# A change to a kernel

A Trainium2 kernel in Tile. Each change is traced through the code before it is run; then its result is given, and at the end why.

## The inputs

From the reference program:

~~~python
D_MODEL = 1024
BATCH = 1
SEQ = 1024
DEPTH = 2
DEC_BATCH = 1
DEC_SEQ = 32
PAST_LEN = 512
CHUNK = 64
Q_BLOCK = 128
MLA_HEADS = 4
MLA_NOPE = 64
MLA_ROPE = 32
MLA_V = 64
MLA_Q_LORA = 384
MLA_KV_LORA = 256
ROPE_THETA = 10000.0
GDN_HEADS = 4
GDN_DK = 128
GDN_DV = 128
CONV_W = 4
FOX_HEADS = 4
FOX_HD = 64
FOX_BIAS_INIT = 3.0
N_MEM = 256
MEM_HEADS = 4
MEM_HD = 128
D_FF = 4 * D_MODEL
ALPHA = (2 * DEPTH) ** 0.25
BETA = (8 * DEPTH) ** -0.25
LN_EPS = 1e-5
RMS_EPS = 1e-6
GDN_QK = GDN_HEADS * GDN_DK
GDN_V = GDN_HEADS * GDN_DV
GDN_CONV_DIM = 2 * GDN_QK + GDN_V
FOX_W = FOX_HEADS * FOX_HD
MLA_W = MLA_HEADS * MLA_V
MIX_WIDTH = MLA_W + GDN_V + FOX_W
MEM_W = MEM_HEADS * MEM_HD
IN_SPLITS = (MLA_Q_LORA, MLA_KV_LORA + MLA_ROPE, GDN_QK, GDN_QK, GDN_V, GDN_V, GDN_HEADS, GDN_HEADS,
             FOX_W, FOX_W, FOX_W, FOX_HEADS)
IN_DIM = sum(IN_SPLITS)
kernel_name = 'hybrid_streaming_encoder_step'
~~~

The reference program's inputs, by name, type and shape:

~~~text
x_prompt: float32 [1, 1024, 1024]
x_sample: float32 [1, 32, 1024]
cache_mla_ckv: float32 [2, 1, 512, 256]
cache_mla_kpe: float32 [2, 1, 512, 32]
cache_fox_k: float32 [2, 1, 512, 4, 64]
cache_fox_v: float32 [2, 1, 512, 4, 64]
cache_fox_logf: float32 [2, 1, 512, 4]
state_gdn: float32 [2, 1, 4, 128, 128]
state_gdn_conv: float32 [2, 1, 3, 1536]
cache_mem_k: float32 [2, 1, 256, 4, 128]
cache_mem_v: float32 [2, 1, 256, 4, 128]
mem_prompt: float32 [1, 256, 1024]
ln_in_g: float32 [1024]
ln_in_b: float32 [1024]
w_in: float32 [2, 1024, 3500]
qa_g: float32 [2, 384]
kva_g: float32 [2, 256]
w_uq: float32 [2, 384, 384]
w_ukv: float32 [2, 256, 512]
gdn_conv_w: float32 [2, 4, 1536]
gdn_a_log: float32 [2, 4]
gdn_dt_bias: float32 [2, 4]
gdn_norm_g: float32 [2, 128]
fox_bf: float32 [2, 4]
w_out: float32 [2, 1024, 1024]
w_xq: float32 [2, 1024, 512]
w_mk: float32 [2, 1024, 512]
w_mv: float32 [2, 1024, 512]
w_xo: float32 [2, 512, 1024]
w_ff1: float32 [2, 1024, 4096]
w_ff2: float32 [2, 4096, 1024]
ln_g: float32 [2, 3, 1024]
ln_b: float32 [2, 3, 1024]
~~~

## The kernel

This version passes the check below. Parts that the changes do not touch are left out, as marked.

~~~python
import math
from contextlib import ExitStack
import numpy as np
import concourse.bass as bass
import concourse.tile as tile
from concourse import mybir
F32 = mybir.dt.float32
F32R = mybir.dt.float32r
BF16 = mybir.dt.bfloat16
AF = mybir.ActivationFunctionType
ALU = mybir.AluOpType
AX = mybir.AxisListType
D = 1024
SEQ = 1024
NS = 32
T = SEQ + NS
PAST = 512
DEPTH = 2
NCH = 3
CW = T // NCH
CHUNKS = [(i * CW, CW) for i in range(NCH)]
HT, QT = T // 2, T // 4
EARLY = 4
ROW = 1062
H = 4
NT = SEQ // 128
ALPHA = (2 * DEPTH) ** 0.25
NEG = -1e30
P_LNG, P_LNB, P_QAG, P_KVG, P_CW, P_GNG, P_AL, P_B12, P_LAYER = 0, 24, 48, 51, 53, 101, 102, 106, 118
P_ING, P_INB, P_N = 2 * P_LAYER, 2 * P_LAYER + 8, 2 * P_LAYER + 16
C_ID, C_U, C_MG, C_EY1, C_FXS, C_HB, C_N = 0, 128, 256, 384, 416, 448, 450
def weave(a, b, n):
    for _ in a:
        for _ in range(n):
            next(b, None)
    for _ in b:
        pass
class Net:
    def __init__(self, ctx, tc, I, O):
        self.tc, self.nc, self.I, self.O = tc, tc.nc, I, O
        self.sb = ctx.enter_context(tc.tile_pool(name="sb", bufs=1))
        self.pp = ctx.enter_context(tc.tile_pool(name="pp", bufs=1, space=bass.MemoryType.PSUM))
        self.dp = ctx.enter_context(tc.tile_pool(name="dp", bufs=1, space=bass.MemoryType.DRAM))
        self.n = 0
        self.last_pv = []
        self.nsc = self.ncp = self.nps = 0
        self.todo = None
    BUFS = dict(u=6, r=6, k=1, x=4, q=3, gq=1, m=4, ln=2, S=3, sv=1, sqk=2, ws=2)
    PSUM = dict(w=3, s=2, t=1, o=2)
    def nm(self, s):
        self.n += 1
        return f"{s}_{self.n}"
    def tl(self, tag, shape, dt=F32, name="t", bufs=None):
        return self.sb.tile(list(shape), dt, tag=tag, bufs=bufs or self.BUFS[tag], name=self.nm(name))
    def col(self, name, n, bufs=1):
        return self.sb.tile([128, n], F32, tag="c_" + name, bufs=bufs, name=self.nm(name))
    def ps(self, tag):
        return self.pp.tile([128, 512], F32, tag=tag, bufs=self.PSUM[tag], name=self.nm("ps" + tag))
    def const(self, shape, dt, name):
        return self.sb.tile(shape, dt, tag=name, bufs=1, name=name)
    def dram(self, name, shape, dt=F32):
        return self.dp.tile(shape, dt, name=self.nm(name), tag=name, bufs=2)
    def split(self, hi, lo, src, eng=None):
        self.nc.scalar.copy(hi, src)
        (eng or self.nc.vector).tensor_sub(lo, src, hi.bitcast(F32))
    def mm3(self, ps, lhs, rhs, first, last):
        mm = self.nc.tensor.matmul
        mm(ps, lhs[0], rhs[0], start=first, stop=False)
        mm(ps, lhs[0], rhs[1], start=False, stop=False)
        return mm(ps, lhs[1], rhs[0], start=False, stop=last)
    def unit(self, src, cols=1024, tags="ww"):
        lo, hi = (self.tl(t, [128, 1024], F32R, name="wu", bufs=8 if t == "w" else None) for t in tags)
        for c in range(0, cols, 512):
            raw = self.tl("ws", [128, 512], name="ws")
            self.nc.sync.dma_start(raw, src[:, c:c + 512])
            self.split(hi[:, c:c + 512], lo[:, c:c + 512], raw)
        return hi, lo
    def k3(self, u, nk):
        return [a.rearrange("p (k m) -> p k m", k=nk) for a in u]
    def rsqrt(self, out, x, eps, scale=1.0):
        self.nc.scalar.activation(out, x, AF.Ln, bias=eps, scale=scale)
        self.nc.scalar.activation(out, out, AF.Exp, scale=-0.5)
    def par(self, l, off, i=0):
        c = l * P_LAYER + off + i
        return self.prm[:, c:c + 1]
    def consts(self):
        nc, I = self.nc, self.I
# ... lines 88 to 112 left out
        nc.vector.memset(self.eps6, 1e-6)
    def layer_norm(self, Y, g, b, X, c, dst, pe="", n=4, last=False):
        nc = self.nc
        c0 = c * CW
        cs = slice(c0, c0 + CW)
        y = lambda k: Y[k // 4][:, k % 4, cs]
        total = lambda ps, x, k=0, n=1: nc.tensor.matmul(ps[:, :CW], self.o1024, x, start=k == 0, stop=k == n - 1)
        pm = self.ps("o")
        if "s" in pe:
            for k in range(8):
                total(pm, y(k), k, 8)
        else:
            s = self.tl("ln", [128, CW], name="lns")
            nc.vector.tensor_add(s, y(0), y(1))
            for k in range(2, 8):
                nc.vector.tensor_add(s, s, y(k))
            total(pm, s)
        pv = self.ps("o")
        a = None
        some = [(k // 4, slice(k % 4, k % 4 + n)) for k in range(0, 8, n)]
        wide = lambda x: x[:, None, :].to_broadcast([128, n, CW])
        for j, (i, kn) in enumerate(some):
            nc.vector.tensor_sub(Y[i][:, kn, cs], Y[i][:, kn, cs], wide(pm[:, :CW]))
            for k in range(n * j, n * j + n):
                q = self.tl("q" if a else "ln", [128, CW], name="lnq")
                nc.scalar.activation(q, y(k), AF.Square)
                if "q" in pe:
                    total(pv, q, k, 8)
                elif k:
                    nc.vector.tensor_add(a, a, q)
                a = a or q
        if "q" not in pe:
            total(pv, a)
        rs = self.tl("q", [128, CW], name="lnr")
        self.rsqrt(rs, pv[:, :CW], self.eps5)
        for j, (i, kn) in enumerate(some):
            Yk = Y[i][:, kn, cs]
            nc.vector.tensor_mul(Yk, Yk, wide(rs))
            for k in range(n * j, n * j + n):
                if X is None and c == NCH - 1 and k % 2:
                    nc.vector.tensor_scalar(y(k), y(k), g[:, k:k + 1], b[:, k:k + 1], ALU.mult, ALU.add)
                else:
                    nc.scalar.activation(y(k), y(k), AF.Identity, bias=b[:, k:k + 1], scale=g[:, k:k + 1])
            if X is not None:
                hi, lo = (x[i][:, kn, cs] for x in X)
                self.split(hi, lo, Yk)
        if dst is not None:
            for i in range(2):
                (nc.sync if last else nc.gpsimd).dma_start(dst[:, 4 * i:4 * i + 4, cs], Y[i][:, :, cs])
    def new_x(self):
        return [[self.tl("u", [128, 4, ROW], F32R, name="X") for _ in range(2)] for _ in range(2)]
    def new_y(self, src, fill=True):
        Y = [self.tl("u", [128, 4, ROW], name="Y") for _ in range(2)]
        if fill:
            for c in range(NCH):
                self.fill_y(Y, src, c)
        return Y
    def fill_y(self, Y, src, c):
        cs = slice(c * CW, (c + 1) * CW)
        for i in range(2):
            self.nc.sync.dma_start(Y[i][:, :, cs], src[:, 4 * i:4 * i + 4, cs])
    def proj(self, W, rhs, nk, evict, chunks=range(NCH), order=None):
        for c in chunks:
            ps = self.ps("w")
            order = order or range(nk)
            for k in order:
                self.mm3(ps[:, :CW], [a[:, k, :] for a in W], rhs(k, c), k == order[0], k == order[-1])
            evict(c, ps[:, :CW])
    def xr(self, X):
        return lambda k, c: [x[k // 4][:, k % 4, c * CW:(c + 1) * CW] for x in X]
    def silu(self, y, n):
        nc = self.nc
        t = self.tl("x", [128, ROW], name="sg")[:, :n]
        nc.scalar.activation(t, y, AF.Exp, scale=-1.0)
        nc.scalar.activation(t, t, AF.Ln, bias=1.0)
        nc.scalar.activation(t, t, AF.Exp, scale=-1.0)
        nc.vector.tensor_mul(y, y, t)
    def gates(self, l, misc):
        nc = self.nc
        S = lambda name, n=36: self.col(name, n)
        pt = self.ps("t")
        for t in range(NT + 1):
            n = 128 if t < NT else NS
            nc.tensor.transpose(pt[:n, 32 * t:32 * t + 32], misc[64:96, 128 * t:128 * t + n], self.ident[64:96, 64:96])
        tmp = self.tl("r", [128, 7, 108], name="gt")
        x, ab, e, u, ru, lu, mn = (tmp[:, i, 0:108] for i in range(7))
# ... lines 199 to 237 left out
        G = S("G")
        nc.vector.memset(G, 0.0)
        nc.vector.tensor_copy(G[:, 0:32], pg[:, 0:32])
        nc.vector.tensor_copy(G[:NS, 32:36], pg[:NS, 32:36])
        GL = S("GL")
        nc.vector.tensor_copy(GL, pg[:, 36:72])
        eG, eGL, dk = S("eG"), S("eGL"), S("dk")
        nc.scalar.activation(eG, G, AF.Exp)
        nc.scalar.activation(eGL, GL, AF.Exp)
        nc.vector.tensor_sub(dk, GL, G)
        nc.scalar.activation(dk, dk, AF.Exp)
        pr = self.ps("t")
        nc.tensor.transpose(pr[:36, :128], G, self.ident)
        gr = self.tl("m", [128, 128], name="gr")
        nc.scalar.copy(gr[:36], pr[:36, :128])
        gd = self.dram("gd", [36, 128])
        nc.scalar.dma_start(gd, gr[:36])
        return dict(G=v3(G), eG=v3(eG), eGL=v3(eGL), dk=v3(dk), beta=b3, gd=gd, logf=f3)
    def gdn_proj(self, l, h, X, more=(), park=False):
        nc, I, O = self.nc, self.I, self.O
        if park:
            far = self.dram("qkvz", [4, 128, ROW])
            row = lambda j: self.tl("x", [128, ROW], name="yp")
        else:
            out = self.tl("u", [128, 4, ROW], name="qkvz")
            row = lambda j: out[:, j]
        xps = []
        def conv(j):
            ct = 4 * j + h
            xp = xps[j]
            nc.gpsimd.dma_start(O["conv"][l, 0, ct], xp[:, 1024:1027])
            nc.gpsimd.dma_start(O["conv"][l, 1, ct], xp[:, 1059:1062])
            y = row(j)[:, :1059]
            cw = lambda i: self.par(l, P_CW, 4 * ct + i)
            nc.scalar.activation(y, xp[:, 0:1059], AF.Copy, scale=cw(0))
            for i in range(1, 4):
                nc.vector.scalar_tensor_tensor(y, xp[:, i:i + 1059], cw(i), y, ALU.mult, ALU.add)
            self.silu(y, 1059)
            if park:
                nc.gpsimd.dma_start(far[j, :, :1059], y)
        def evict(j):
            def fn(c, ps):
                xp = xps[j]
                c0 = c * CW
                n = min(CW, SEQ - c0)
                nc.scalar.copy(xp[:, 3 + c0:3 + c0 + n], ps[:, :n])
                if c == 0:
                    nc.vector.memset(xp[:, 0:3], 0.0)
                    nc.scalar.dma_start(xp[:, 1027:1030], I["conv_past"][l, 4 * j + h])
                if n < CW:
                    nc.scalar.copy(xp[:, 1030:1062], ps[:, n:])
            return fn
        if more:
            jobs = list(more)
            for j in range(3):
                xps.append(self.tl("xr"[j % 2], [128, ROW], name="xp"))
                jobs.append((self.k3(self.unit(I["w_in"][l, 4 * h + j]), 8), evict(j)))
            for c in range(NCH):
                for W, ev in jobs:
                    self.proj(W, self.xr(X), 8, ev, [c])
            for j in range(3):
                conv(j)
        else:
            for j in range(3):
                xps.append(self.tl("x", [128, ROW], name="xp"))
                self.proj(self.k3(self.unit(I["w_in"][l, 4 * h + j]), 8), self.xr(X), 8, evict(j))
                if j:
                    conv(j - 1)
        W = self.k3(self.unit(I["w_in"][l, 4 * h + 3]), 8)
        z = row(3)
        self.proj(W, self.xr(X), 8, lambda c, ps: nc.scalar.copy(z[:, c * CW:(c + 1) * CW], ps))
        if not more:
            conv(2)
        self.silu(z[:, :T], T)
        if not park:
            return out
        nc.gpsimd.dma_start(far[3, :, :T], z[:, :T])
        out = self.tl("u", [128, 4, ROW], name="qkvz")
        for j, n in enumerate((1059, 1059, 1059, T)):
# ... lines 317 to 320 left out
    def gdn_norms(self, ssk, beta):
        nc = self.nc
        n = ssk.shape[-1]
        rk, irk, nb2 = (self.col(a, 8, bufs=2)[:, :n] for a in ("drk", "dirk", "dnb2"))
        self.rsqrt(rk, ssk, self.eps6)
        nc.vector.scalar_tensor_tensor(irk, ssk, 1e-6, rk, ALU.add, ALU.mult)
        nc.vector.tensor_mul(nb2, rk, rk)
        nc.vector.scalar_tensor_tensor(nb2, nb2, -1.0, beta, ALU.mult, ALU.mult)
        return irk, nb2
    def gdn_rq(self, q):
        nc = self.nc
        sq = self.tl("r", [128, ROW], name="sq")
        nc.scalar.activation(sq[:, :SEQ], q[:, :SEQ], AF.Square)
        ps = self.ps("s")
        for t in range(NT):
            g, a = t % 4, t // 4
            nc.tensor.matmul(ps[32 * g:32 * g + 32, 128 * a:128 * a + 128], self.ones[:, 0:32], sq[:, 128 * t:128 * t + 128],
                             start=True, stop=True, tile_position=(0, 32 * g))
        for a in range(2):
# ... lines 340 to 346 left out
    def substitute(self, L, W, pr):
        nc = self.nc
        for j in range(15):
            m = 15 - j
            nc.vector.tensor_mul(pr[:, :, :m], L[:, j:j + 1, j + 1:].to_broadcast([128, 8, m]),
                                 W[:, :, j:j + 1].to_broadcast([128, 8, m]))
            nc.vector.tensor_add(W[:, :, j + 1:], W[:, :, j + 1:], pr[:, :, :m])
# ... lines 354 to 357 left out
        ps = lambda: self.ps("s")[:p, :32 * nt].rearrange("p (t n) -> p t n", t=nt)
# ... lines 359 to 362 left out
        py = ps()
# ... lines 364 to 384 left out
    def gdn_inverse(self, Nt, beta):
# ... lines 386 to 388 left out
        W, pr, L = v(inv[:, 0:128], 8), v(inv[:, 128:256], 8), v(inv[:, 256:512], 16)
        R, TTw, T64 = v(inv[:, 0:256]), v(inv[:, 256:512]), v(inv[:, 512:1024])
        T, Z = T64[:, :, 0:32], T64[:, :, 32:64]
        TT, D, B = Nt, T, pr
# ... lines 393 to 419 left out
        py = self.level(Z, T, TTw, R, 4, NT)
# ... lines 421 to 433 left out
        for t in range(NT):
            Q = T64[:, t, 0:32]
# ... lines 436 to 451 left out
    def token_major(self, out, src, cols, n, scale):
        nc = self.nc
        for t in range(0, len(cols), 4):
            m = min(4, len(cols) - t)
            pt = self.ps("t")
            for i in range(m):
                c = cols[t + i]
                nc.tensor.transpose(pt[:n, 128 * i:128 * i + 128], src[:, c:c + n], self.ident)
            for i in range(m):
                nc.scalar.activation(out[:n, t + i], pt[:n, 128 * i:128 * i + 128], AF.Copy, scale=scale[:n, t + i:t + i + 1])
        return out
    def gdn_step(self, S, kT, qT, TT, Pt, kd, vs, eG, eGL, nb2, o, n, first=False):
        nc = self.nc
        m = lambda: self.tl("m", [128, 128], name="m")
# ... lines 466 to 490 left out
    def gdn_out(self, l, h, o, rq, z):
# ... lines 492 to 501 left out
        for t in range(0, NT, 4):
# ... lines 503 to 505 left out
            for a in range(0, 512, 256):
                c0 = 128 * t + a
                raw = self.tl("gq", [128, 256], name="mxs")
                nc.vector.scalar_tensor_tensor(raw, pt[:, a:a + 256], self.par(l, P_GNG), z[:, c0:c0 + 256], ALU.mult, ALU.mult)
                nc.gpsimd.dma_start(self.mix[2 + h, :, c0:c0 + 256], raw)
    def gdn_head(self, l, h, gt, y):
# ... lines 512 to 524 left out
        S = None
        for t in range(NT):
            cs = slice(128 * t, 128 * t + 128)
            S = self.gdn_step(S, k[:, cs], q[:, cs], TT[:, t], Pt[:, t], kd[:, t], vs[:, t],
# ... lines 529 to 531 left out
    def gdn_sample(self, l, gt):
        nc, I, O = self.nc, self.I, self.O
        n = NS
        sq = self.tl("r", [128, H, 2, NS], name="ssq")
        nc.scalar.activation(sq, self.samp[:, :, 0:2], AF.Square)
        pss = self.ps("s")
        for j in range(2):
            for h in range(H):
                nc.tensor.matmul(pss[:n, 4 * j + h:4 * j + h + 1], sq[:, h, j], self.ones[:, 0:1], start=True, stop=True)
        ss = self.col("sssq", 8)
        nc.vector.memset(ss, 1.0)
# ... lines 543 to 546 left out
        nc.vector.tensor_scalar_mul(self.rq, self.rq, 128.0 ** -0.5)
        w = self.tl("gq", [128, 4, H, 32], name="sw")
        Gb, Nt, TT, W = (w[:, j] for j in range(4))
        nc.scalar.dma_start(Gb[:n], gt["gd"][None, 32:36, 0:n].to_broadcast([n, H, n]))
# ... lines 551 to 563 left out
        at = lambda a: a[:n, None, :].to_broadcast([n, H, 32])
# ... lines 565 to 575 left out
        nc, I, O = self.nc, self.I, self.O
        n = NS
        two = lambda name: (lambda t: (t[:, 0], t[:, 1]))(self.tl("r", [128, 2, H, 128], name=name))
        S, vs = two("sS")
# ... lines 580 to 632 left out
    def attend(self, heads, V, scale, tl, c0):
# ... lines 634 to 649 left out
        for h, pieces in enumerate(heads):
            P = self.tl("r", [128, ROW], name="P")
# ... lines 652 to 664 left out
    def later(self, fn):
        todo, self.todo = self.todo, fn
        if todo:
            todo()
    def attend_out(self, Ps, kts, r, V, tl, c0):
        nc, tc = self.nc, self.tc
        po = self.ps("o")
        with tc.issue_after(self.last_pv[-2]) if len(self.last_pv) > 1 else ExitStack():
            for k0 in range(0, kts, 2):
                ks = range(k0, min(k0 + 2, kts))
                pt = self.ps("s")
                PT = self.tl("x", [128, 2, 2, 128], name="PT")
# ... lines 677 to 693 left out
    def mask(self, ps, m):
        self.nc.tensor.matmul(ps, self.idb, m, start=False, stop=True)
    def attend_sample(self, kk, q, kn, K, Vn, Vp, mask, scale, tl0):
# ... lines 697 to 703 left out
        P = self.tl("k", [128, ROW], name="sP")
# ... lines 705 to 719 left out
        PT = self.wt([128, 5, 128], "sPT")
        def transposed():
            pt = self.ps("s")
            p2 = self.ps("s")
            for t in range(4):
                nc.tensor.transpose(pt[:, 128 * t:128 * t + 128], P[:, 512 + 128 * t:640 + 128 * t], self.ident)
            nc.tensor.transpose(p2[:n, 0:128], P[:, 0:n], self.ident)
            nc.scalar.copy(PT[:, 0:4], pt)
            nc.vector.tensor_copy(PT[:n, 4], p2[:n, 0:128])
        def out():
            po = self.ps("o").rearrange("p (a n) -> p a n", a=2)
            for h in range(H):
                o = po[64 * (h % 2):64 * (h % 2) + 64, h // 2, 0:n]
                cs = slice(32 * h, 32 * h + 32)
                pos = (0, 64 * (h % 2))
                for i in range(4):
                    nc.tensor.matmul(o, Vp(i, h), PT[:, i, cs], start=i == 0, stop=False, tile_position=pos)
                nc.tensor.matmul(o, Vn[:n, h], PT[:n, 4, cs], start=False, stop=True, tile_position=pos)
            raw = self.tl("q", [128, 2, n], name="mxs")
            nc.scalar.copy(raw, po[:, :, 0:n])
            nc.scalar.dma_start(self.mix[tl0:tl0 + 2, :, SEQ:T].rearrange("a p n -> p a n"), raw)
# ... lines 741 to 755 left out
    def wt(self, shape, name, dt=F32):
        return self.tl("w", shape, dt, name=name, bufs=8)
    def raw_unit(self, src, cols=1024):
        t = self.tl("w", [128, 1024], name="wr", bufs=8)
        self.nc.sync.dma_start(t[:, :cols], src)
        return t
    def mla_lora(self, l, X):
        I, L0 = self.I, l * P_LAYER
# ... lines 764 to 769 left out
        for i0, n, g, up in ((20, 3, P_QAG, self.up_q), (23, 2, P_KVG, self.up_kv)):
            if n == 3:
                U = [self.raw_unit(I["w_uq"][l, hp], 768) for hp in range(2)]
            else:
                U = self.raw_unit(I["w_ukv"][l])
            W = [self.k3(self.unit(I["w_in"][l, i0 + i]), 8) for i in range(n)]
# ... lines 776 to 787 left out
    def up_q(self, l, U, raw, c):
# ... lines 789 to 792 left out
        for h in range(H):
            W = U[h // 2][:, 384 * (h % 2):384 * (h % 2) + 384].rearrange("p (k m) -> p k m", k=3)
# ... lines 795 to 833 left out
    def mla_past(self, l):
        nc, I = self.nc, self.I
        self.mkp = self.dram("mkp", [2, 128, PAST])
        self.mvp = self.dram("mvp", [PAST, 256])
        U = self.raw_unit(I["w_ukv"][l])
# ... lines 839 to 849 left out
        for t in range(4):
# ... lines 851 to 856 left out
            yield
    def kpe(self, l, misc):
        nc, I, O = self.nc, self.I, self.O
        tab = self.tl("r", [128, ROW], name="tab")
# ... lines 861 to 876 left out
    def park_v(self, dst, ps, n=128):
        f = self.tl("q", [128, 256], name="vb")
        self.nc.scalar.copy(f[:n], ps[:n, :256])
        self.nc.gpsimd.dma_start(dst, f[:n])
        return f
    def load_v(self, src):
        V = [self.wt([128, 4, 256], "V") for _ in range(2)]
        for i, v in enumerate(V):
            self.nc.sync.dma_start(v, src[512 * i:512 * i + 512].rearrange("(t p) d -> p t d", p=128))
        return V
    def sample_v(self, src, name):
        v = self.tl("sv", [128, H, 64], name=name)
        self.nc.sync.dma_start(v[:NS].rearrange("p h d -> p (h d)"), src)
        return v
    def mla_head(self, h):
        A = self.tl("u", [128, 4, ROW], F32R, name="mlaA")
        hr = slice(64 * (h % 2), 64 * (h % 2) + 64)
        self.nc.sync.dma_start(A[0:96, 0:2, :T].bitcast(F32), self.mqd[h])
        self.nc.sync.dma_start(A[0:64, 2:4, :SEQ].bitcast(F32), self.mkd[h // 2, hr])
        self.nc.sync.dma_start(A[64:96, 2:4, :T].bitcast(F32), self.kped)
        return A
    def mla_sample(self, l):
        nc, I = self.nc, self.I
        K = [self.wt([128, 2, 512], "mlaK") for _ in range(2)]
        for hp in range(2):
            nc.sync.dma_start(K[hp][0:64], self.mkp[hp].rearrange("(a p) n -> p a n", a=2))
            for hh in range(2):
                nc.sync.dma_start(K[hp][64:96, hh], I["kpe_past"][l])
        Vp = self.wt([128, 4, H, 64], "mlaVp")
        nc.sync.dma_start(Vp.rearrange("p t h d -> p t (h d)"), self.mvp.rearrange("(t p) d -> p t d", p=128))
        Vn = self.sample_v(self.mvd[SEQ:T], "mlaVn")
        return lambda: self.attend_sample(96, self.mqs, self.mks, lambda h: K[h // 2][0:96, h % 2], Vn, lambda i, h: Vp[:, i, h],
                                          None, 96.0 ** -0.5, 0)
    def mla_attend(self, hp, A, V, b):
        def scores(a, q0, lo, hi):
            w = max(hi - lo, 256)
            def fn(ps):
                diag = hi == q0 + 128
                self.mm3(ps, [a[0:96, i, q0:q0 + 128] for i in range(2)],
                         [a[0:96, 2 + i, lo:lo + w] for i in range(2)], True, not diag)
                if diag:
                    self.mask(ps[:, hi - lo - 128:hi - lo], self.mmla)
            return hi - lo, w, fn
        self.attend_pair(scores, A, V, 96.0 ** -0.5, hp, hp, b)
    def attend_pair(self, scores, A, V, scale, hp, tl, b):
        ke = 128 * b + 128
        cut = (0, ke) if ke <= 512 else (0, ke // 2, ke)
        heads = [[scores(a, 128 * b, lo, hi) for lo, hi in zip(cut, cut[1:])] for a in A[2 * hp:2 * hp + 2]]
        self.attend(heads, [V[t // 4][:, t % 4, 128 * hp:128 * hp + 128] for t in range(NT)], scale, tl, 128 * b)
    def fox_proj(self, l, X):
        nc, I, O = self.nc, self.I, self.O
# ... lines 928 to 930 left out
        for i in range(4):
            W = self.k3(self.unit(I["w_in"][l, 16 + i]), 8)
# ... lines 933 to 960 left out
    def fox_cum(self, l, gt):
        nc, I = self.nc, self.I
# ... lines 963 to 978 left out
        F = self.col("F", 52)
# ... lines 980 to 1010 left out
    def fox_sample(self, l):
        nc, I, f = self.nc, self.I, self.frd
        ld = nc.sync.dma_start
        K = [self.wt([128, 2, 512], "foxK") for _ in range(2)]
        qs, ks = (self.tl("sqk", [128, H, NS], name="fqs") for _ in range(2))
        nc.vector.memset(qs[64:66], 1.0)
        nc.vector.memset(ks[64:66], 1.0)
# ... lines 1018 to 1032 left out
    def fox_attend(self, hp, A, V, b):
        nc = self.nc
        def scores(a, q0, lo, hi):
            w = max(hi - lo, 256)
            def fn(ps):
                diag = hi == q0 + 128
                qc = slice(q0, q0 + 128)
                nc.tensor.matmul(ps, a[:, 0, qc], a[:, 2, lo:lo + w], start=True, stop=False)
                nc.tensor.matmul(ps, a[0:68, 1, qc], a[0:68, 3, lo:lo + w], start=False, stop=not diag)
                if diag:
                    self.mask(ps[:, hi - lo - 128:hi - lo], self.mfox)
            return hi - lo, w, fn
        self.attend_pair(scores, A, V, 64.0 ** -0.5, hp, 6 + hp, b)
    def add_proj(self, Y, units, nk, rhs, ms, chunks=range(NCH), first=True, order=None):
        nc = self.nc
        for m in ms:
            def evict(c, ps):
                y = Y[m // 4][:, m % 4, c * CW:(c + 1) * CW]
                if first:
                    nc.vector.scalar_tensor_tensor(y, y, ALPHA, ps, ALU.mult, ALU.add)
                else:
                    nc.vector.tensor_add(y, ps, y)
            self.proj(units[m], rhs, nk, evict, chunks, order)
    def pair_units(self, src):
        U = []
        for u in range(4):
            a = [x.rearrange("p (m k n) -> p m k n", m=2, k=4) for x in self.unit(src[u])]
            U += [[x[:, i] for x in a] for i in range(2)]
        return U
    def mem_load(self):
        M = [self.tl("r", [128, 4, 256], name="ms") for _ in range(2)]
        for i in range(2):
            self.nc.sync.dma_start(M[i], self.I["memT"][:, 4 * i:4 * i + 4])
        return M
    def mem_kv(self, l, M):
        nc, I, O = self.nc, self.I, self.O
        self.kvd[l] = self.dp.tile([128, H, 768], F32, name=f"kvd_{l}", tag=f"kvd_{l}", bufs=1)
        mt = lambda k: M[k // 4][:, k % 4]
        for h in range(H):
            W = self.raw_unit(I["w_mk"][l, h]).rearrange("p (k m) -> p k m", k=8)
            ps = self.ps("w")
            for k in range(8):
                nc.tensor.matmul(ps[:, :256], W[:, k], mt(k), start=k == 0, stop=k == 7)
            f = self.tl("q", [128, 256], name="mk")
            nc.scalar.copy(f, ps[:, :256])
            nc.gpsimd.dma_start(O["mem_k"][l, h], f)
            b = self.tl("x", [128, 2, 256], F32R, name="mkv")
            self.split(b[:, 0], b[:, 1], f)
            nc.gpsimd.dma_start(self.kvd[l][:, h, 0:512], b.rearrange("p i n -> p (i n)").bitcast(F32))
            yield
        for i in range(2):
            W = [self.raw_unit(I["w_mv"][l, i, j]).rearrange("p (k m) -> p k m", k=4) for j in range(2)]
            ps = self.ps("w").rearrange("p (t n) -> p t n", t=2)
            for t in range(2):
                for k in range(8):
                    nc.tensor.matmul(ps[:, t], mt(k)[:, 128 * t:128 * t + 128], W[k // 4][:, k % 4], start=k == 0, stop=k == 7)
            f = self.tl("q", [128, 2, 256], name="mv")
            nc.scalar.copy(f, ps)
            nc.gpsimd.dma_start(O["mem_v"][l, :, 256 * i:256 * i + 256].rearrange("(t p) n -> p t n", p=128), f)
            for t in range(2):
                nc.gpsimd.dma_start(self.kvd[l][:, 2 * i:2 * i + 2, 512 + 128 * t:640 + 128 * t],
                                    f[:, t].rearrange("p (h n) -> p h n", h=2))
            yield
    def mem_scores(self, q, KV, c):
        nc = self.nc
        scale = 128.0 ** -0.5
        P = self.tl("q", [128, 2, 256], name="mP")
        st = self.col("msm", 4, 4)
        mx, sm = st[:, 0:2], st[:, 2:4]
        ps = self.ps("w").rearrange("p (b n) -> p b n", b=2)
        for b in range(2):
            self.mm3(ps[:, b], [x[:, c + 128 * b:c + 128 * b + 128] for x in q], (KV[:, 0], KV[:, 1]), True, True)
        nc.vector.tensor_reduce(mx, ps, axis=AX.X, op=ALU.max)
# ... lines 1106 to 1112 left out
    def mem_out(self, P, KV, out):
# ... lines 1114 to 1118 left out
        PT = self.tl("x", [128, 512], name="mPT")
# ... lines 1120 to 1126 left out
    def mem_sample(self, l, qs, out):
        nc, I = self.nc, self.I
        n = NS
        scale = 128.0 ** -0.5
        KV = self.tl("u", [128, H, 2, 256], name="KVs")
        nc.sync.dma_start(KV, I["mem_past"][l])
        ps = self.ps("w")
        for h in range(H):
            nc.tensor.matmul(ps[n * h:n * h + n, :256], qs[:, h], KV[:, h, 0], start=True, stop=True, tile_position=(0, n * h))
        P = self.tl("q", [128, 256], name="msP")
# ... lines 1137 to 1146 left out
        PT = self.tl("q", [128, 256], name="msPT")
# ... lines 1148 to 1158 left out
    def operand(self, his, los):
        rows = []
        for kinds in (his, los):
            row = []
            for kind in kinds:
                n = 4 // len(his) if kind in "rxk" else 1
                t = self.sb.tile([128, n, HT], F32R, tag=dict(g="gq", s="samp").get(kind, kind),
                                 bufs=self.BUFS.get(kind, 1), name=self.nm("X"))
                row += [(t, i, n) for i in range(n)]
            rows.append(row)
# ... lines 1169 to 1174 left out
        at = lambda k, c: [r[k][0][:, r[k][1], c * QT:(c + 1) * QT] for r in rows]
        return parts, at
    def large(self):
        t = self.tl("u", [128, 2, 4, HT], F32R, name="X")
        return [(k, 2, t[:, 0, k:k + 2], t[:, 1, k:k + 2]) for k in (0, 2)], lambda k, c: [t[:, s, k, c * QT:(c + 1) * QT] for s in range(2)]
    def split_block(self, parts, B):
        for k, n, hi, lo in parts:
            self.split(hi, lo, B[:, k:k + n])
    def blocks(self, Y):
        return [[Y[i][:, :, n * HT:(n + 1) * HT] for n in range(2)] for i in range(2)]
    def first_blocks(self, Y):
        X = []
        for i, kinds in enumerate((("rr", "rr"), ("rr", "xx"))):
            parts, at = self.operand(*kinds)
            self.split_block(parts, self.blocks(Y)[i][0])
            X.append(at)
        return X
# ... lines 1192 to 1195 left out
        def sub(out, a, b, eng=self.nc.vector):
            for h in halves:
                eng.tensor_sub(out[:, h], a[:, h], b[:, h])
# ... lines 1199 to 1210 left out
    def mix_weights(self, src, first=False):
# ... lines 1212 to 1216 left out
        def split(x):
            t = self.wt([128, 2, 512], "wu", F32R)
            self.split(t[:, 0], t[:, 1], x)
            return t.rearrange("p s (k m) -> p s k m", k=4)
        W = [None, None] if first else [split(A11), split(A12)]
# ... lines 1222 to 1227 left out
    def block_product(self, w, x):
        ps = {}
        for c in range(2):
            ps[c] = self.ps("wsowsowt"[self.nps % 8])[:, :QT]
            self.nps += 1
            for k in range(4):
                self.mm3(ps[c], w(k), x(k, c), k == 0, k == 3)
        return ps
    def ffn_first(self, l, X):
# ... lines 1237 to 1239 left out
        for j in range(EARLY):
            W = self.k3(self.unit(self.I["w_ff1"][l, 2 * j]), 8)
# ... lines 1242 to 1253 left out
    def ffn_up(self, l, X, W):
        nc, I = self.nc, self.I
        for j in range(16):
            if j:
                W = self.mix_weights(I["w_ff1"][l, 2 * j:2 * j + 2], j < EARLY)
            def product(i):
                ps.update(self.block_product(lambda k: [W[i][:, s, k] for s in range(2)], X[i]))
            def plus(out, x):
                for c in range(2):
                    nc.vector.tensor_add(out[:, c], ps[c], x[:, c])
            def square(i, n, x, c=0):
                nc.scalar.activation(x, x, AF.Relu)
                nc.scalar.activation(x, x, AF.Square)
                m = x.shape[1] * QT
                nc.gpsimd.dma_start(self.hid[2 * j + i, :, n * HT + c * QT:n * HT + c * QT + m], x.rearrange("p c n -> p (c n)"))
# ... lines 1269 to 1273 left out
            else:
# ... lines 1275 to 1277 left out
                product(1)
                c11 = [self.tl("ln", [128, 1, QT], name="ff") for _ in range(2)]
                for c in range(2):
                    nc.vector.tensor_add(c11[c][:, 0], ps[c], c12[:, c])
# ... lines 1282 to 1287 left out
            c21 = new()
            p5 = dict(ps)
            product(4)
            plus(c21, c12)
# ... lines 1292 to 1302 left out
    def ffn_down(self, l, Y, norm):
        nc, I = self.nc, self.I
        for g in range(8):
            hid = []
            for j in range(4):
                if g % 2:
                    lo, hi = (self.tl(t, [128, ROW], F32R, name="hid")[:, :T] for t in ("rr", "rr", "rx", "xx")[j])
                else:
                    if j % 2 == 0:
                        two = self.tl("u", [128, 4, ROW], F32R, name="hid")
                    lo, hi = (two[:, 2 * (j % 2) + i, :T] for i in range(2))
                nc.sync.dma_start(lo.bitcast(F32), self.hid[4 * g + j])
                self.split(hi, lo, lo.bitcast(F32))
                hid.append((hi, lo))
            rhs = lambda k, c: [x[:, c * CW:(c + 1) * CW] for x in hid[k]]
            if g < 7:
                for u in range(4):
                    a = [x.rearrange("p (m k n) -> p m k n", m=2, k=4) for x in self.unit(I["w_ff2"][l, g, u])]
                    self.add_proj(Y, {2 * u + i: [x[:, i] for x in a] for i in range(2)}, 4, rhs, (2 * u, 2 * u + 1), first=g == 0)
            else:
                U = self.pair_units(I["w_ff2"][l, g])
                for c in range(NCH):
                    self.add_proj(Y, U, 4, rhs, range(8), [c], first=False)
                    norm(c)
    def layer(self, l, X, xd, last):
        nc, I, O = self.nc, self.I, self.O
        L0 = l * P_LAYER
        self.mix = self.dram("mix", [8, 128, T])
        self.samp = self.tl("samp", [128, H, 4, NS], name="samp", bufs=1)
        M = self.mem_load()
        W = self.k3(self.unit(I["w_misc"][l]), 8)
        misc = self.tl("x", [128, ROW], name="misc")
        y = self.gdn_proj(l, 0, X, [(W, lambda c, ps: nc.scalar.copy(misc[:, c * CW:(c + 1) * CW], ps))])
        for _ in self.mem_kv(l, M):
            pass
        gt = self.gates(l, misc)
        self.kpe(l, misc)
        self.fox_cum(l, gt)
        self.gdn_head(l, 0, gt, y)
        y = self.gdn_proj(l, 1, X)
        self.gdn_head(l, 1, gt, y)
        for h in (2, 3):
            y = self.gdn_proj(l, h, X, park=True)
            self.gdn_head(l, h, gt, y)
        TT, Gb = self.gdn_sample(l, gt)
        self.mla_lora(l, X)
        weave(self.fox_proj(l, X), self.mla_past(l), 1)
        Vm = self.load_v(self.mvd)
        A = [self.mla_head(h) for h in range(H)]
        ms = self.mla_sample(l)
        step = self.gdn_sample_step(l, gt, TT, Gb)
        for hp in range(2):
            rest = ()
            for b in range(NT):
                self.mla_attend(hp, A, Vm, b)
                if hp == 1 and b == 1:
                    rest = ms()
                elif rest:
                    rest[0]()
                    rest = rest[1:]
                if hp and b > 1:
                    next(step, None)
        for _ in step:
            pass
        Vf = self.load_v(self.fvd)
        A = [self.fox_head(h) for h in range(H)]
        fs = self.fox_sample(l)
        rest = ()
        for hp in range(2):
            for b in range(NT):
                self.fox_attend(hp, A, Vf, b)
                if hp == 0 and b == 3:
                    rest = fs()
                elif rest:
                    rest[0]()
                    rest = rest[1:]
        self.later(None)
        M = self.new_x()
        U = {}
        order = (2, 3, 4, 5, 0, 1, 6, 7)
        def load(ks, c0, c1):
            cs = slice(c0 * CW, c1 * CW)
            for k in ks:
                nc.sync.dma_start(M[1][k // 4][:, k % 4, cs].bitcast(F32), self.mix[k, :, cs])
        def split(c):
            cs = slice(c * CW, (c + 1) * CW)
            for k in order[::2]:
                hi, lo = (x[k // 4][:, k % 4:k % 4 + 2, cs] for x in M)
                self.split(hi, lo, lo.bitcast(F32))
        def units(m0, m1):
            for m in range(m0, m1):
                U[m] = self.k3(self.unit(I["w_out"][l, m], tags="ww" if m < 4 else ("rr", "rr", "rr", "xx")[m - 4]), 8)
# ... lines 1395 to 1398 left out
        Y = self.new_y(xd, False)
        self.fill_y(Y, xd, 0)
        units(4, 8)
        load(order[:], 1, 2)
        self.fill_y(Y, xd, 1)
        split(1)
        load(order[:], 2, 3)
        self.fill_y(Y, xd, 2)
        split(2)
        X = M
        xd = self.dram("xd", [128, 8, T])
        for c in range(NCH):
            self.add_proj(Y, U, 8, self.xr(M), range(8), [c], order=order)
            self.layer_norm(Y, *self.lnp(L0, 0), X, c, xd, ("","","")[c])
        U = [self.k3(self.unit(I["w_xq"][l, h]), 8) for h in range(H)]
        q = [[self.tl("rrrkrrrx"[4 * x + h], [128, ROW], F32R, name="xq") for x in range(2)] for h in range(H)]
        qs = self.tl("sqk", [128, H, NS], name="xqs")
        def evict(h):
            def fn(c, ps):
                cs = slice(c * CW, (c + 1) * CW)
                nc.scalar.copy(q[h][0][:, cs], ps)
                nc.vector.tensor_sub(q[h][1][:, cs], ps, q[h][0][:, cs].bitcast(F32))
                if c == NCH - 1:
                    nc.scalar.copy(qs[:, h], ps[:, CW - NS:])
            return fn
        for c in range(NCH):
            for h in range(H):
                self.proj(U[h], self.xr(X), 8, evict(h), [c])
        KV = self.tl("u", [128, H, 768], F32R, name="KV")
# ... lines 1428 to 1430 left out
        M = [self.tl("u", [128, H, ROW], F32R, name="mo") for _ in range(2)]
        rest = self.mem_sample(l, qs, [x[:, :, SEQ:T] for x in M])
        Y = self.new_y(xd)
        for g in range(4):
            for h in range(H):
                P = self.mem_scores(q[h], kv[h], 256 * g)
                self.later(lambda P=P, h=h, g=g: self.mem_out(P, kv[h], [x[:, h, 256 * g:256 * g + 256] for x in M]))
                if g > 0:
                    next(rest, None)
        self.later(None)
        U = self.pair_units(I["w_xo"][l])
        X = []
        yd = self.dram("yd", [128, 8, T])
        for c in range(NCH):
            self.add_proj(Y, U, 4, lambda k, c: [x[:, k, c * CW:(c + 1) * CW] for x in M], range(8), [c])
            self.layer_norm(Y, *self.lnp(L0, 1), None, c, yd, ("", "", "sq")[c])
            if c == 1:
                X = self.first_blocks(Y)
        self.ffn_first(l, X)
        W = self.mix_weights(I["w_ff1"][l, 0:2], True)
        self.ffn_up(l, self.mix_blocks(Y, X), W)
        Y = self.new_y(yd)
        Xn = None if last else self.new_x()
        xd = O["y"].rearrange("(k p) t -> p k t", p=128) if last else self.dram("xd", [128, 8, T])
        self.ffn_down(l, Y, lambda c: self.layer_norm(Y, *self.lnp(L0, 2), Xn, c, xd, "sq" if last and c == NCH - 1 else "", 2 if last and c == NCH - 1 else 4, last))
        return Xn, xd
    def lnp(self, L0, i):
        g, b = L0 + P_LNG + 8 * i, L0 + P_LNB + 8 * i
        return self.prm[:, g:g + 8], self.prm[:, b:b + 8]
    def run(self):
        with self.tc.manual_schedule(engines={mybir.EngineType.SP}):
            self.consts()
            Y = self.new_y(self.I["xT"], True)
            X = self.new_x()
            xd = self.dram("xd", [128, 8, T])
            self.kvd = {}
            for c in range(NCH):
                self.layer_norm(Y, self.prm[:, P_ING:P_ING + 8], self.prm[:, P_INB:P_INB + 8], X, c, xd, ("sq", "s", "s")[c])
            for l in range(DEPTH):
                X, xd = self.layer(l, X, xd, l == DEPTH - 1)
_OUTS = dict(y=(D, T), ckv=(DEPTH, 256, T), kpe=(DEPTH, 32, T), fk=(DEPTH, 256, T), fv=(DEPTH, T, 256),
             logf=(DEPTH, T, H), gdn=(DEPTH, 2, H, 128, 128), conv=(DEPTH, 2, 12, 128, 3),
             mem_k=(DEPTH, H, 128, 256), mem_v=(DEPTH, 256, 512))
def _constants():
    i = np.arange(128)
    up = i[:, None] <= i[None, :]
    neg = np.float32(NEG)
    cst = np.zeros((128, C_N), np.float32)
    cst[:, C_ID:C_ID + 128] = np.eye(128)
    cst[:, C_U:C_U + 128] = up
    cst[:, C_MG:C_MG + 128] = np.where(up, 0, neg)
    msk = np.concatenate([np.where((i[None, :] // 64) <= (i[:, None] // 64), 0, neg),
                          np.where(i[None, :] <= i[:, None], 0, neg)], 1).astype(np.float32)
    cst[:, C_FXS:C_FXS + 32] = np.where(i[None, :32] <= i[:, None] % 32, 0, neg)
    r = i[:32]
    lev = []
    for m in (1, 2, 4, 8, 16):
        lev.append((r[:, None] // (2 * m) == r[None, :] // (2 * m)) & (r[:, None] // m < r[None, :] // m))
# ... lines 1489 to 1491 left out
    msk = np.concatenate([msk, np.tile(np.concatenate(lev, 1), (4, 1)).astype(np.float32)], 1)
    cst[:, C_EY1:C_EY1 + 32] = np.tile(np.eye(32), (4, 1))
# ... lines 1494 to 1502 left out
def _layout(x):
    A = {k: np.asarray(v) for k, v in x.items()}
    out = {}
    out["cst"], out["msk"], out["tab"], out["eye"] = _constants()
    def fm(a):
        return a.reshape(-1, 128, a.shape[-1]).transpose(1, 0, 2)
# ... lines 1509 to 1511 left out
    def mtiles(w, cols):
        cols = np.asarray(cols)
        w = np.concatenate([w, np.zeros((w.shape[0], 1), w.dtype)], 1)[:, cols]
        k = w.shape[0] // 128
        return w.reshape(k, 128, -1, 128).transpose(2, 1, 0, 3).reshape(-1, 128, k * 128)
# ... lines 1517 to 1524 left out
    kp = o_kpe + r(32)
    misc = list(kp) + list(np.roll(kp, 16)) + list(o_ga + r(4)) + list(o_gb + r(4)) + list(o_ff + r(4))
    misc += [-1] * (128 - len(misc))
    L = range(DEPTH)
    w_in = A["w_in"]
    out["w_in"] = np.stack([mtiles(w_in[l], cols) for l in L])
    out["w_misc"] = np.stack([mtiles(w_in[l], misc)[0] for l in L])
    out["w_fv"] = np.stack([w_in[l][:, o_fv:o_fv + 256].reshape(2, 4, 128, 256).transpose(0, 2, 1, 3).reshape(2, 128, 1024) for l in L])
    uq = []
    for h in range(H):
        uq += list(96 * h + r(96)) + list(96 * h + 64 + np.roll(r(32), 16))
    out["w_uq"] = np.stack([mtiles(A["w_uq"][l], uq).reshape(2, 2, 128, 384).transpose(0, 2, 1, 3).reshape(2, 128, 768) for l in L])
    ukv = A["w_ukv"].reshape(DEPTH, 2, 128, H, 128)
    kpart, vpart = ukv[..., :64].reshape(DEPTH, 2, 128, 256), ukv[..., 64:].reshape(DEPTH, 2, 128, 256)
    out["w_ukv"] = np.concatenate([p.transpose(0, 2, 1, 3).reshape(DEPTH, 128, 512) for p in (kpart, vpart)], 2)
    for k in ("w_out", "w_xq", "w_mk", "w_ff1"):
        out[k] = np.stack([mtiles(A[k][l], r(A[k].shape[2])) for l in L])
    out["w_mv"] = A["w_mv"].reshape(DEPTH, 2, 4, 128, 2, 256).transpose(0, 4, 1, 3, 2, 5).reshape(DEPTH, 2, 2, 128, 1024)
    out["w_xo"] = np.stack([mtiles(A["w_xo"][l], r(D)).reshape(4, 2, 128, 512).transpose(0, 2, 1, 3).reshape(4, 128, 1024) for l in L])
    out["w_ff2"] = np.stack([np.stack([mtiles(A["w_ff2"][l][512 * g:512 * g + 512], r(D)).reshape(4, 2, 128, 512)
# ... lines 1545 to 1553 left out
    out["prm"] = np.concatenate(prm, 1)
    out["conv_past"] = A["state_gdn_conv"][:, 0].reshape(DEPTH, 3, 12, 128).transpose(0, 2, 3, 1)
    out["state"] = A["state_gdn"][:, 0]
    out["ckv_past"] = A["cache_mla_ckv"][:, 0].reshape(DEPTH, PAST, 2, 128).transpose(0, 3, 2, 1)
    out["kpe_past"] = A["cache_mla_kpe"][:, 0].transpose(0, 2, 1)
    out["fk_past"] = A["cache_fox_k"][:, 0].reshape(DEPTH, PAST, 2, 128).transpose(0, 2, 3, 1)
    out["fv_past"] = A["cache_fox_v"][:, 0].reshape(DEPTH, PAST, 256)
    out["logf_past"] = A["cache_fox_logf"][:, 0].reshape(DEPTH, 4, 128, H).transpose(0, 2, 3, 1).reshape(DEPTH, 128, 16)
    mk = A["cache_mem_k"][:, 0].transpose(0, 3, 2, 1)
    mv = A["cache_mem_v"][:, 0].reshape(DEPTH, 2, 128, H, 128).transpose(0, 2, 3, 1, 4).reshape(DEPTH, 128, H, 256)
    out["mem_past"] = np.stack([mk, mv], 3)
    return {k: np.ascontiguousarray(v, dtype=np.float32) for k, v in out.items()}
def kernel(**inputs):
    import concourse.bacc as _bacc
    import concourse.tile as _tile
    from concourse.bass_utils import run_bass_kernel_spmd as _run
    nc = _bacc.Bacc("TRN2", target_bir_lowering=False, num_devices=1)
    arrays, I, O = {}, {}, {}
    for name, a in _layout(inputs).items():
        arrays[f"in_{name}_dram"] = a
        I[name] = nc.dram_tensor(f"in_{name}_dram", a.shape, F32, kind="ExternalInput").ap()
    for name, shape in _OUTS.items():
        O[name] = nc.dram_tensor(f"out_{name}_dram", shape, F32, kind="ExternalOutput").ap()
# ... lines 1577 to 1581 left out
def _assemble(g):
    y = g["y"].T
    res = [y[None, :SEQ], y[None, SEQ:]]
    for s in (slice(0, SEQ), slice(SEQ, T)):
        n = s.stop - s.start
        i = 0 if s.start == 0 else 1
        res += [g["ckv"][:, None, :, s].transpose(0, 1, 3, 2), g["kpe"][:, None, :, s].transpose(0, 1, 3, 2),
                g["fk"][:, None, :, s].transpose(0, 1, 3, 2).reshape(DEPTH, 1, n, H, 64),
                g["fv"][:, None, s].reshape(DEPTH, 1, n, H, 64), g["logf"][:, None, s], g["gdn"][:, None, i],
                g["conv"][:, i].transpose(0, 3, 1, 2).reshape(DEPTH, 1, 3, 1536)]
        if i == 0:
            res += [g["mem_k"].transpose(0, 3, 1, 2)[:, None], g["mem_v"].reshape(DEPTH, 1, 256, H, 128)]
    return tuple(np.ascontiguousarray(a) for a in res)
~~~

## The check

Each version is built for the chip and then run in the instruction-level simulator with its race detector on. The run must end, and the outputs must be finite and agree with the reference within bounds. A version can fail by a data race, a semaphore race, a deadlock, NaN or inf, wrong values, a read of memory that it has not written, or a refusal by the build. The simulator fills memory that was never written with NaN and refuses most reads of bytes that still belong to an earlier tile. Tile gives a tile its slot at its first write; tiles of one tag take their slots in the order in which the code first writes them, while other ready work may be reordered; a deadlock over slots is found when the kernel is built.

## Change 1, to the kernel above

~~~diff
--- before.py
+++ after.py
@@ -45,7 +45,7 @@
         self.last_pv = []
         self.nsc = self.ncp = self.nps = 0
         self.todo = None
-    BUFS = dict(u=6, r=6, k=1, x=4, q=3, gq=1, m=4, ln=2, S=3, sv=1, sqk=2, ws=2)
+    BUFS = dict(u=6, r=5, k=1, x=4, q=3, gq=1, m=4, ln=2, S=3, sv=1, sqk=2, ws=2)
     PSUM = dict(w=3, s=2, t=1, o=2)
     def nm(self, s):
         self.n += 1
~~~

### Trace

1. The diff has one hunk. `BUFS` changes `r=6` to `r=5`. Tag `r` loses one of its SBUF slots. The largest printed `r` tile is `[128, ROW]` of 4 bytes, 4248 bytes a partition. No shape, index, semaphore or PSUM tag is altered. Space only shrinks, so no sum is needed.

2. The question is whether some stretch of the kernel keeps six `r` tiles live with work that cannot end before the sixth is written. Light users first. `mem_load` makes two `r` tiles (`M`), and `gdn_proj` with `more` adds one, `"xr"[1]`. That is three. `gates` adds `gt` after `mem_kv` has read `M`. These fit in five.

3. The attention part takes one `P` per head in `attend`. `gdn_sample_step` takes pairs through `two(...)`, and its middle is left out, as is `attend`. How many of its tiles overlap cannot be formed from the printed lines. No verdict rests on it.

4. `ffn_down`, odd `g`: tags `("rr", "rr", "rx", "xx")` give 2+2+1 = 5 `r` tiles and 3 `x` tiles. Five slots hold them all, with less prefetch only. The next odd `g` comes after the reads of this one in program order. This place closes.

5. The `w_out` units: `tags="ww" if m < 4 else ("rr", "rr", "rr", "xx")[m - 4]`, called by `units(4, 8)`. U[4] takes r1 and r2, U[5] r3 and r4, U[6] r5 and r6, U[7] two `x`. In `unit` each 512-column half runs `self.split(hi[...], lo[...], raw)`: first `scalar.copy(hi, src)`, then `tensor_sub(lo, src, hi)`. So U[6].hi takes the fifth slot at its first write, and U[6].lo is the sixth tile.

6. When can a slot come back for U[6].lo? The earliest candidate is U[4]. Its readers are `for c in range(NCH): self.add_proj(Y, U, 8, self.xr(M), range(8), [c], order=order)`. Trips are c=0 with m=0..7, c=1 with m=0..7, c=2 with m=0..7. The last reader of U[4] is m=4 at c=2, and U[5] ends at m=5, c=2. Nothing releases them sooner.

7. Can m=4, c=2 run while U[6].lo waits? It reads columns 704..1055 of `M`, brought by `load(order[:], 2, 3)`, a set of `nc.sync.dma_start` calls written after `units(4, 8)`. The raw pieces of U[6] use tag `ws` with `ws=2`. Piece c=0 of U[6] is held because its `tensor_sub` into lo has no slot, and piece c=512 is held likewise. Both `ws` slots are occupied. The first `ws` load of U[7] then waits for one of them. `run` places SP under `manual_schedule(engines={mybir.EngineType.SP})`, so the sync DMAs are taken to keep their written order, and the loads of `M` for chunks 1 and 2 stand behind it. The loop is: U[6].lo waits for U[4]; U[4] waits for m=4, c=2; that waits for the load of chunk 2; that waits for the `ws` slot; that waits for U[6].lo.

8. Does this rest only on the SP order? A second place checks it. The queries use `"rrrkrrrx"[4 * x + h]`. For x=0 the tags are r,r,r,k and for x=1 r,r,r,x, six `r` tiles again. First writes run q[0][0], q[0][1], q[1][0], q[1][1], q[2][0], q[2][1]. The sixth needs q[0] or q[1] released, but `mem_scores(q[h], kv[h], 256 * g)` reads them up to g=3.

9. Could other ready work reach g=3 for h=0 or 1? Each `proj` takes a `w` PSUM tile, and `w=3`. Evicting h=2 at c=0 needs `tensor_sub` into q[2][1], so that bank is held. The banks of h=2 at c=1 and at c=2 are held likewise. That is all three. `mem_scores` also opens with `self.ps("w")`, whose first writes follow in code order, so it never gets a bank. The cycle closes with no SP assumption.

10. A third place: `first_blocks` asks for `("rr", "rr")` and `("rr", "xx")`. With `n = 4 // len(his)` and one tile per letter that is 4+2 = 6 `r` tiles, which `ffn_first` and `ffn_up` read later. Their bodies are partly left out, so this stays a possible repeat only.

11. Weighing: no data is exposed, since a tile without a slot is not written and a waiting reader does not read. Races, NaN and wrong values therefore do not come first. The slot cycle at `w_out`, and independently the certain one at the queries, stop the schedule. The forecast is a deadlock over slots of tag `r`, found when the kernel is built.

Verdict before the run: it deadlocks (chance of passing: 2 in 100).

### Result

The version deadlocked.

~~~text
DeadlockException: Deadlock detected!
Tile ws_1419_8083 (needed by I-8084, InstDMACopy from kernel.py::75) is waiting for a slot of tag 'ws' of pool 'sb' (bufs=2); all of that tag's slots are held by ws_1415_8073, ws_1416_8077.
Tile wu_1413_8071 (needed by I-8076, InstTensorTensor from kernel.py::65) is waiting for a slot of tag 'r' of pool 'sb' (bufs=5); all of that tag's slots are held by wu_1405_8051, wu_1406_8052, wu_1409_8061, wu_1410_8062, wu_1414_8072.
If the tiles on a line above must be live at the same time, raise bufs= for their tag or give some of them another tag.
  line 1577, in kernel: with _tile.TileContext(nc) as tc:
~~~

## Why change 1 failed

Another version passed the same check. Against the failing version (the hunks that bear on the fault; 6 others are left out):

~~~diff
--- before.py
+++ after.py
@@ -45,7 +45,7 @@
         self.last_pv = []
         self.nsc = self.ncp = self.nps = 0
         self.todo = None
-    BUFS = dict(u=6, r=5, k=1, x=4, q=3, gq=1, m=4, ln=2, S=3, sv=1, sqk=2, ws=2)
+    BUFS = dict(u=6, r=6, k=1, x=4, q=3, gq=1, m=4, ln=2, S=3, sv=1, sqk=2, ws=2)
     PSUM = dict(w=3, s=2, t=1, o=2)
     def nm(self, s):
         self.n += 1
~~~

`r=5` leaves five slots where the `w_out` units need six. `units(4, 8)` uses `("rr", "rr", "rr", "xx")[m - 4]`, so U[4], U[5] and U[6] take two `r` tiles each. The message lists the holders: wu_1405, wu_1406, wu_1409, wu_1410 and wu_1414. The last is U[6]'s hi. Its lo, wu_1413, is first written by the `tensor_sub` I-8076 and gets no slot.

The raw pieces ws_1415 and ws_1416 stay held because the two subtractions into that lo, one for each 512-column half, still have to read them, so ws_1419, U[7]'s first load, waits in I-8084. U[4] would be free only after m=4 at c=2. Its operand comes from `load(order[:], 2, 3)`, written on SP behind `units(4, 8)`. Independently, m=7 at c=0 lacks U[7], and its `w` tile must be first written before those of c=1 and c=2. Either way U[4] is never released.

The deciding rule is that a tile gets its slot at first write, and tiles of one tag do so in code order. It comes from the stated check, and the message agrees. Hunk 1, `r=6`, is the cure: six tiles get six slots. The passing kernel has the same unit lines and was protected by that number alone.

On a chip. The build stops while the instructions are being ordered, so no program exists and nothing reaches a chip.

The trace in hindsight. The forecast was right. Steps 5 to 7 decided it, and the message names the same two waits: a `tensor_sub` on tag `r` and a load on tag `ws`. 

Step 7 rested on a guess that SP keeps its written order. The result fits it, and the code order of first writes on tag `w` closes the cycle without it. Step 3 and step 10 rested on left-out lines, and the result leaves step 10 open.

The second fault, in steps 8 and 9, recounts correctly: `"rrrkrrrx"` holds six `r` against five slots, and h=2 at c=0, 1 and 2 holds all three `w` banks. It was not run, since the build stopped earlier. The passing version does not have it, because `r=6` fits all six.

To carry over. When a change lowers a tag's `bufs`, count in first-write order the tiles of that tag that all stay live until one shared last reader, here the last chunk of a loop. Then check whether that reader's loads and PSUM tiles stand behind the tile that gets no slot.
